# A change to a kernel

A Trainium2 kernel in raw Bass. Each change is traced through the code before it is run; then its result is given, and at the end why.

## The inputs

From the reference program:

~~~python
D_MODEL = 1024
BATCH = 1
SEQ = 1024
DEPTH = 1
GLA_HEADS = 4
GLA_KEY_DIM = D_MODEL // 2
GLA_VALUE_DIM = D_MODEL
GLA_HEAD_K = GLA_KEY_DIM // GLA_HEADS
GLA_HEAD_V = GLA_VALUE_DIM // GLA_HEADS
GATE_RANK = 16
GATE_NORMALIZER = 16.0
CHUNK = 64
POOL_GROUPS = 4
POOL_WIDTH = D_MODEL // 2
POOL_GROUP_W = POOL_WIDTH // POOL_GROUPS
POOL_OUT_GROUP_W = D_MODEL // POOL_GROUPS
POOL_WINDOWS = (2, 4, 8, 16)
N_BRANCHES = 2
D_FF = -(-8 * D_MODEL // (3 * 256)) * 256
IN_WIDTH = 2 * GLA_KEY_DIM + 2 * GLA_VALUE_DIM + 2 * GATE_RANK + POOL_WIDTH + N_BRANCHES * D_MODEL
EPS = 1e-6
ML_HEADS = 4
ML_QK = 64
ML_V = 128
ML_CONV = 4
ML_CHUNK = 64
MLA_HEADS = 8
MLA_NOPE = 64
MLA_ROPE = 32
MLA_V = 64
MLA_Q_RANK = 256
MLA_KV_RANK = 128
ROPE_THETA = 10000.0
Q_BLOCK = 128
D_FF_2 = 4 * D_MODEL
ML_WIDTH = ML_HEADS * ML_V
MLA_WIDTH = MLA_HEADS * MLA_V
MIX_WIDTH = ML_WIDTH + MLA_WIDTH
QK_COLS = 2 * ML_HEADS * ML_QK
GATE_COLS = 2 * ML_HEADS
_drawn_inputs = setup_inputs
def setup_inputs(seed=0):
    out = dict(first_inputs(seed))
    for name, value in second_inputs(seed + 1).items():
        if name != "x":
            out[name + "_2"] = value
    return out
def setup_inputs(seed=0):
    import zlib
    import numpy as np
    out = dict(_drawn_inputs(seed))
    spreads = {}
    factors = {'b_decay_fwd': 3.6,
     'b_decay_bwd': 3.493,
     'conv_b_2': 23.009,
     'q_norm_2': 6.955,
     'kv_norm_2': 4.3,
     'ml_head_norm_2': 8.0}
    for name, (base, spread) in spreads.items():
        noise = np.random.default_rng([zlib.crc32(name.encode()), seed]).standard_normal(out[name].shape)
        drawn = base * np.exp(spread * noise) if base else spread * noise
        out[name] = jnp.asarray(drawn.astype(out[name].dtype))
    for name, factor in factors.items():
        out[name] = (out[name] * factor).astype(out[name].dtype)
    return out
~~~

## The kernel

This version passes the check below. Parts that the changes do not touch are left out, as marked.

~~~python
import itertools
from contextlib import ExitStack
import concourse.bass as bass
from concourse import mybir
ALU = mybir.AluOpType
ACT = mybir.ActivationFunctionType
AX = mybir.AxisListType
F32 = mybir.dt.float32
F32R = mybir.dt.float32r
I32 = mybir.dt.int32
BF16 = mybir.dt.bfloat16
P = 128
# ... lines 13 to 15 left out
HALF = 512
EPS = 1e-6
GH = 4
C = T // P
# ... lines 20 to 164 left out
def two_block_kernel(nc, A, out):
# ... lines 166 to 191 left out
    with ctx:
        def sb(name, shape, dt=F32, c=ctx):
            return c.enter_context(nc.sbuf_tensor(name, shape, dt))
        S = {n: ctx.enter_context(nc.semaphore(n)) for n in SEMS}
        for n in PAIRED:
            S[n] = [ctx.enter_context(nc.semaphore(f"{n}{i}")) for i in range(2)]
        for n, (earlier, _) in {**LATER, **LATER_PAIRED}.items():
# ... lines 199 to 214 left out
        PS = [ctx.enter_context(nc.psum_tensor(f"ps{i}", [P, T], F32)) for i in range(4)]
# ... lines 216 to 223 left out
        ones = sb("ones", [P, P])
# ... lines 225 to 227 left out
        small = sb("small", [P, 64])
        emcol = sb("emcol", [P, 32])
# ... lines 230 to 233 left out
        def tok(i):
            return bytok[:, i * C:(i + 1) * C].rearrange("p (c o) -> p c o", o=1)
        def by_tile(t):
            return t.rearrange("p (c t) -> p c t", c=C)
# ... lines 238 to 257 left out
        m2hi = sb("m2hi", [P, KT, T], F32R, s_m2)
        m2lo = sb("m2lo", [P, KT, T], F32R, s_m2)
# ... lines 260 to 267 left out
        with ExitStack() as s:
# ... lines 269 to 271 left out
            wsum = sb("wsum", [P, T], F32, s)
# ... lines 273 to 321 left out
        def load_unit(sp, u, src, nk=KT, parts=None):
# ... lines 323 to 337 left out
        def split_head(pool, h, i):
            u, nk, s = head_unit(h, i)
            r, hi, lo = raw[:, u.par, s], whi[:, u.par, s], wlo[:, u.par, s]
# ... lines 341 to 353 left out
        def split_unit(pool, u, nk=KT):
            n = nk * P
            r, h, lo = raw[:, u.par, 0:n], whi[:, u.par, 0:n], wlo[:, u.par, 0:n]
# ... lines 357 to 370 left out
        def mm_unit(pe, u, xhi, xlo, nk=KT, wait_k=None, pair=None, to=None, ks=None, w=None, begin=True, end=True,
# ... lines 372 to 379 left out
            hi, lo = w or (whi[:, u.par, :], wlo[:, u.par, :])
            for k in ks:
# ... lines 382 to 384 left out
                for n, (w, x) in enumerate(((w_h, xhi), (w_h, xlo), (w_l, xhi))):
                    for b in halves:
                        mm = pe.matmul(out[:, b * HALF:(b + 1) * HALF], w,
# ... lines 388 to 397 left out
        def norm_add(dve, name, k, src=None):
# ... lines 399 to 409 left out
        def sum_tokens(pe, pair, tiles):
            for c in range(C):
                for k, src in enumerate(tiles):
                    mm = pe.matmul(PS[pair][:, c * P:(c + 1) * P], src[:, c * P:(c + 1) * P], ones[:, :],
                                   start=(k == 0), stop=(k == len(tiles) - 1))
            return mm
        def spread_tokens(pe, pair, diagonal):
            for b in range(2):
                mm = pe.matmul(PS[pair][:, b * HALF:(b + 1) * HALF], ones[:, :],
# ... lines 419 to 470 left out
        def store_dve(dve, u, first, before, pair=None):
# ... lines 472 to 639 left out
        def gla_pe(pe):
            pe.wait_ge(S["gla_loaded"], 48)
            pe.wait_ge(S["unit_out"][1], MID0 // 2)
            def z(h, d):
# ... lines 644 to 647 left out
                for b in range(2):
                    mm = pe.matmul(PS[3 - 2 * d][:, b * HALF:(b + 1) * HALF], wup[:, d, h * P:(h + 1) * P],
# ... lines 650 to 666 left out
            def scores(h, d):
# ... lines 668 to 674 left out
                for c in range(C):
                    mm = pe.matmul(PS[1][:, c * P:(c + 1) * P], ks[:, c * P:(c + 1) * P],
# ... lines 677 to 687 left out
            def keys_values(h, d):
                pe.wait_ge(S["kdtok_ready"], 2 * h + d + 1)
                for i, c in enumerate(order(d)[:C - 1]):
                    mm = pe.matmul(PS[3 - i // 4][:, i % 4 * 256:(i % 4 + 1) * 256], kdtok[:, c, :],
# ... lines 692 to 695 left out
            def output(h):
# ... lines 697 to 699 left out
                for e in range(2):
                    for c in range(C):
# ... lines 702 to 707 left out
                        for i, (w, x) in enumerate(terms):
                            mm = pe.matmul(o, w, x, start=(i == 0), stop=(i == len(terms) - 1))
                    mm.then_inc(S["o_ready"], 1)
            def square_sum(h):
                pe.wait_ge(S["o_norm"], 4 * h + 1)
                if h < GH - 1:
                    pe.wait_ge(S["z_min"], 2 * h + 3)
                    pe.wait_ge(S["z_log"], 6 * h + 7)
                sum_tokens(pe, 3, [mn]).then_inc(S["o_sum"], 1)
# ... lines 717 to 750 left out
        def low_o(dve, k):
# ... lines 752 to 754 left out
            if k == 5:
                dve.wait_ge(S["o_lo"], O_ORDER.index(7) + 1)
# ... lines 757 to 760 left out
        def gla_act(act):
# ... lines 762 to 766 left out
            def gate_log(h, d):
# ... lines 768 to 774 left out
                act.activation(lt[:, :], lt[:, :], ACT.Exp, scale=-1.0).then_inc(S["z_log"], 1)
                act.wait_ge(S["z_log"], 3 * n + 2)
                act.activation(lt[:, :], lt[:, :], ACT.Ln, bias=1.0).then_inc(S["z_log"], 1)
            for h in range(GH):
                for d in range(2):
# ... lines 780 to 782 left out
                    for i, (ready, src, scale) in enumerate(
# ... lines 784 to 790 left out
                        act.activation(Ering[m % 2], src[:, :], ACT.Exp, scale=scale).then_inc(S["e_ready"], 1)
# ... lines 792 to 827 left out
        def gla_dve(dve):
# ... lines 829 to 860 left out
            for h in range(GH):
                for d in range(2):
# ... lines 863 to 912 left out
                    for i in range(C - 1):
# ... lines 914 to 918 left out
                        if i == 0:
                            ins = dve.tensor_copy(St[:, d, od[1], :], kv)
                        else:
                            dve.wait_ge(S["state_step"], (C - 1) * n + i)
                            ins = dve.scalar_tensor_tensor(
                                out=St[:, d, od[i + 1], :], in0=St[:, d, od[i], :],
                                scalar=small[:, 40 + od[i]:41 + od[i]], in1=kv, op0=ALU.mult, op1=ALU.add)
                        ins.then_inc(S["state_step"], 1)
# ... lines 927 to 938 left out
                dve.reciprocal(tok(0), tok(0)).then_inc(S["o_norm"], 1)
# ... lines 940 to 987 left out
        def merge_pe(pe):
            def ya(j):
# ... lines 990 to 994 left out
                mm_unit(pe, u, m2hi, m2lo, to=ya_bank(j), ks=O_ORDER if j == 0 else None,
                        wait_k=(lambda k: pe.wait_ge(S["o_lo"], O_ORDER.index(k) + 1)) if j == 0 else None)
            def yb(j):
# ... lines 998 to 1005 left out
                for b in range(2):
                    mm = pe.matmul(yb_bank(j)[:, b * HALF:(b + 1) * HALF],
                                   wpool[:, j // 2, j % 2 * P:(j % 2 + 1) * P],
                                   pooled[:, b * HALF:(b + 1) * HALF], start=True, stop=True)
                mm.then_inc(S["yb_ready"], 1)
# ... lines 1011 to 1031 left out
        def merge_dve(dve):
# ... lines 1033 to 1039 left out
            def pool(g):
# ... lines 1041 to 1058 left out
                for n, (t, count) in enumerate(edges):
                    ins = dve.scalar_tensor_tensor(out=pooled[:, t:t + 1], in0=pooled[:, t:t + 1],
                                                   scalar=1.0 / count, in1=ub[:, t:t + 1],
                                                   op0=ALU.mult, op1=ALU.subtract)
                ins.then_inc(S["pooled_ready"], 1)
# ... lines 1064 to 1127 left out
        def wo_act(act):
            for k in range(KT):
# ... lines 1130 to 1141 left out
                act.activation(stage[:, 1, :], acc[:, k, :], ACT.Square).then_inc(S["sq_done"], 1)
# ... lines 1143 to 1279 left out
        def f1_pe(pe):
# ... lines 1281 to 1285 left out
            for c in range(C):
                mm = pe.matmul(SUMS1[:, c, :], ssq[:, c * P:(c + 1) * P], ones[:, 0:P // 2], start=True, stop=True)
            mm.then_inc(S["norm_sum"], 1)
            product(pe, 3)
            pe.wait_ge(S["norm_mean"], 3 * (NORM_AT["ffn"] + 1))
            for b in range(2):
                mm = pe.matmul(SPREAD1[b], ones[:, :], ssq[:, b * HALF:(b + 1) * HALF], start=True, stop=True)
            mm.then_inc(S["norm_sum"], 1)
# ... lines 1294 to 1377 left out
        def mean1_dve(dve):
            n = NORM_AT["ffn"] + 1
            dve.wait_ge(S["norm_sum"], 2 * n - 1)
            dve.tensor_scalar(tok(0), SUMS1[:, :, 0:1], 1.0 / D, EPS, ALU.mult, ALU.add).then_inc(S["norm_mean"], 1)
            dve.wait_ge(S["norm_mean"], 3 * n - 2)
            dve.reciprocal(tok(0), tok(0)).then_inc(S["norm_mean"], 1)
# ... lines 1384 to 1457 left out
        def fin_squares(act, n):
# ... lines 1459 to 1461 left out
            act.activation(sqa[:, :], acc[:, k, :], ACT.Square).then_inc(S["sq_done"], 1)
            act.wait_ge(S["fin_done"], n)
            act.activation(sqb_[:, :], acc[:, k, :], ACT.Square, scale=col("norm_final", k))\
# ... lines 1465 to 1499 left out
        def in2_weights_pool(pool, i):
            u = Step(U_IN2 + i)
            if i == 0:
                pool.wait_ge(S["w_landed"][u.par], u.landed())
                pool.tensor_tensor(whi_in2[:, :], raw_in2[:, :], ones[:, 0:1].to_broadcast([P, KT * P]), ALU.mult)\
# ... lines 1505 to 1512 left out
        def fin_pe(pe):
            pe.wait_ge(S["sq_added"], SQ_BASE["final"] + KT)
            sum_tokens(pe, 2, [ssqA]).then_inc(S["norm_sum"], 1)
            pe.wait_ge(S["fin_done"], KT)
            sum_tokens(pe, 3, [ssqB]).then_inc(S["norm_sum"], 1)
# ... lines 1518 to 1523 left out
        def fin_means(dve):
            norm_mean(dve, "final", KT)
            dve.wait_ge(S["norm_sum"], 2 * NORM_AT["final"] + 2)
            dve.scalar_tensor_tensor(out=tok(1), in0=by_tile(PS[3][:, :])[:, :, 0:1], scalar=1.0 / D,
                                     in1=tok(0), op0=ALU.mult, op1=ALU.mult).then_inc(S["fin_done"], 1)
            dve.wait_ge(S["fin_done"], KT + 1)
            dve.tensor_scalar(tok(1), tok(1), EPS, None, ALU.add).then_inc(S["fin_done"], 1)
            dve.wait_ge(S["fin_done"], KT + 2)
            dve.reciprocal(tok(1), tok(1)).then_inc(S["fin_done"], 1)
            dve.wait_ge(S["fin_done"], KT + 3)
            dve.tensor_tensor(tok(1), tok(1), tok(0), ALU.mult).then_inc(S["norm_mean"], 1)
# ... lines 1535 to 1585 left out
        def in2_pe(pe):
            pe.wait_ge(*count("s_post", posted(P1_LAST - 1, "12")))
            for j in range(N_IN2):
                if j == 0:
                    mm_unit(pe, Step(U_IN2), g1hi, g1lo, ks=FIN, w=(whi_in2, wlo_in2), wait_k=lambda k:
                            pe.wait_ge(S["lo_ready"], OPERAND["mix2"] + FIN.index(k) + 1))
# ... lines 1592 to 1604 left out
                if j == 9:
                    pe.wait_ge(S["side_sq"], KT + 3)
                    sum_tokens(pe, 3, [lat_s[:, 0, :], lat_s[:, 1, :]]).then_inc(S["lat_sum"], 1)
                    sum_tokens(pe, 2, [lat_s[:, 2, :]]).then_inc(S["lat_sum"], 1)
# ... lines 1609 to 1612 left out
        def in2_act(act):
            for j in range(N_IN2):
# ... lines 1615 to 1620 left out
                if j == 8:
                    act.wait_ge(S["am_t"], 1)
                    act.activation(acol, PS[2][:, 0:32], ACT.Copy)
                    act.activation(emcol[:, :], PS[2][:, 32:64], ACT.Exp, scale=-1.0)
                    act.wait_ge(S["lat_loaded"], 32)
                    for k in range(3):
                        act.activation(lat_s[:, k, :], lat[:, k, :], ACT.Square).then_inc(S["side_sq"], 1)
# ... lines 1628 to 1634 left out
                if j == 12:
                    for k in range(3):
                        act.wait_ge(S["lat_normed"], k + 1)
                        gain = col("q_norm_2", k) if k < 2 else col("kv_norm_2", 0)
                        act.activation(m2hi[:, k, :], lat[:, k, :], ACT.Copy, scale=gain)\
# ... lines 1640 to 1646 left out
        def in2_dve(dve):
            dve.wait_ge(S["rstd_ready"], NORM_AT["mix2"] + 1)
            for j in range(N_IN2):
# ... lines 1650 to 1669 left out
                if j == 13:
                    for k in range(3):
                        gain = col("q_norm_2", k) if k < 2 else col("kv_norm_2", 0)
                        dve.wait_ge(S["latent_hi"], k + 1)
                        dve.scalar_tensor_tensor(out=m2lo[:, k, :], in0=lat[:, k, :], scalar=gain,
                                                 in1=m2hi[:, k, :].bitcast(F32), op0=ALU.mult,
# ... lines 1676 to 1681 left out
        acol = small[:, 0:32]
# ... lines 1683 to 1686 left out
        ptab = small[:, 36:39]
# ... lines 1688 to 1712 left out
        def lat_means(dve):
            for i, n in enumerate((2, 1)):
                dve.wait_ge(S["lat_sum"], i + 1)
                dve.tensor_scalar(tok(i), by_tile(PS[3 - i][:, :])[:, :, 0:1], 1.0 / (n * P), EPS,
                                  ALU.mult, ALU.add).then_inc(S["lat_mean"], 1)
                dve.wait_ge(S["lat_mean"], 3 * i + 1)
                dve.reciprocal(tok(i), tok(i)).then_inc(S["lat_mean"], 1)
# ... lines 1720 to 1730 left out
        def gates_sp(sp):
# ... lines 1732 to 1737 left out
            sp.dma_start(small[0:4, 60:61], A["b_gates_2"][:, 0:4].rearrange("a h -> h a"))\
              .then_inc(S["gates_loaded"], 16)
            sp.dma_start(small[0:4, 61:62], A["b_gates_2"][:, 4:8].rearrange("a h -> h a"))\
# ... lines 1741 to 1746 left out
        def gates_act(act):
            act.wait_ge(S["gates_loaded"], 64)
            bf = small[0:4, 61:62]
            act.activation(lf, fz, ACT.Abs, bias=bf).then_inc(S["f_log"], 1)
            act.wait_ge(S["f_log"], 1)
            act.activation(lf, lf, ACT.Exp, scale=-1.0).then_inc(S["f_log"], 1)
            act.wait_ge(S["f_log"], 2)
            act.activation(lf, lf, ACT.Ln, bias=1.0).then_inc(S["f_log"], 1)
        def gates_dve(dve):
            dve.wait_ge(S["gates_loaded"], 64)
            bi, bf = small[0:4, 60:61], small[0:4, 61:62]
# ... lines 1758 to 1809 left out
                    sp.wait_ge(S["ang_step"], 14)
                    sp.dma_start(kT[RO, :, :], KROPE.rearrange("p (o t) -> p o t", o=1).to_broadcast([32, 8, T]))\
                      .then_inc(S["kr_copied"], 16)
        def mla_pool(pool):
# ... lines 1814 to 1820 stand in the diff
            act.wait_ge(S["vh_t"], h + 1)
            act.activation(Vt[:, :, h, :], turned_values(h).rearrange("p (c e) -> p c e", c=C), ACT.Copy)\
               .then_inc(S["vh_tok"], 1)
        def mla_act(act):
            act.wait_ge(S["unit_done"], U_QKV)
            act.wait_ge(S["cs_moved"], 1)
            for h in range(8):
                uq, uk = Step(U_QKV + 2 * h), Step(U_QKV + 2 * h + 1)
                if h == 3:
# ... lines 1830 to 1835 stand in the diff
                    act.wait_ge(S["vh_t"], h)
                act.activation(VTH[RP, :], PS[uk.par][RP, :], ACT.Copy).then_inc(S["unit_out"][uk.par], 1)
                if h:
                    vt_act(act, h - 1)
            vt_act(act, 7)
            for n, (h, i) in enumerate(NQ):
# ... lines 1842 to 1845 left out
                act.activation(x4[:, n % 2, 0:N], PS[n % 2][:, 0:N], ACT.Exp, bias=sm(n, 1), scale=QK_SCALE,
# ... lines 1847 to 1856 left out
        def sm(n, what):
            c = 40 + 5 * (n % 2) + what
            return small[:, c:c + 1]
        def pt_copy(act, n):
            N = (NQ[n][1] + 1) * P
            act.wait_ge(S["pt_ready"], n + 1)
            if n >= 2:
                act.wait_ge(S["pv_ready"], n - 1)
# ... lines 1865 to 1868 left out
        def mixa(act, q):
            k, t, bank = half_of(q)
            act.wait_ge(S["pv_ready"], 16 * (q // 2) + (12, 16)[q % 2])
            act.activation(m2hi[:, k, t], bank, ACT.Copy).then_inc(S["mixa_hi"], 1)
        def mixa_low(dve, q):
            k, t, bank = half_of(q)
            dve.wait_ge(S["mixa_hi"], q + 1)
            dve.tensor_tensor(m2lo[:, k, t], bank, m2hi[:, k, t].bitcast(F32), ALU.subtract)\
               .then_inc(S["mixa_lo"], 1)
        def mla_dve(dve):
# ... lines 1879 to 1882 left out
            for h in range(8):
# ... lines 1884 to 1886 left out
                if h:
                    dve.wait_ge(S["q_rope"], h)
# ... lines 1889 to 1895 left out
                dve.tensor_tensor(qT[RO, h, :], qT[RO, h, :], x4[RO, 1, :], ALU.add).then_inc(S["q_rope"], 1)
# ... lines 1897 to 1903 left out
            for n, (h, i) in enumerate(NQ):
# ... lines 1905 to 1916 left out
                if 54 <= n < 58:
                    mask_dve(dve, n - 54)
                if 52 <= n < 60 and n % 4 in (0, 1):
                    head_lo(dve, (n - 52) // 4, n % 2)
            normalise(63)
        def mla_pe(pe):
# ... lines 1923 to 1934 left out
            for h in range(8):
                if h == 1:
                    pe.wait_ge(S["lat_rstd"], 2)
                mm_unit(pe, Step(U_QKV + 2 * h), m2hi, m2lo, 2, to=q_bank(h), back=-2 if h else -1,
# ... lines 1939 to 1941 left out
                mm_unit(pe, Step(U_QKV + 2 * h + 1), m2hi[:, 2:3, :], m2lo[:, 2:3, :], 1, w=head_weights(h, 1))
            def scores(n):
                h, i = NQ[n]
                N = (i + 1) * P
                if i == 0:
                    pe.wait_ge(S["q_rope"], h + 1)
                if n >= 2:
                    pe.wait_ge(S["p_ready"], n - 1)
                for b in range(0, N, HALF):
                    w = min(HALF, N - b)
                    mm = pe.matmul(PS[n % 2][:, b:b + w], qT[0:96, h, i * P:(i + 1) * P],
                                   kT[0:96, h, b:b + w], start=True, stop=True)
                mm.then_inc(S["s_ready"], 1)
# ... lines 1955 to 1961 left out
            def values(n):
# ... lines 1963 to 1969 left out
                for j in range(i + 1):
                    mm = pe.matmul(o, Vt[:, j, h, :], x4[:, 2 + n % 2, j * P:(j + 1) * P], start=(j == 0), stop=(j == i))
                mm.then_inc(S["pv_ready"], 1)
# ... lines 1973 to 1990 left out
        NS = 4 * C
        hn, sqb, vTm = acc[:, 0, :], acc[:, 2, :], acc[:, 3, :]
        omT = [acc[:, 4, :], acc[:, 5, :]]
        HS = 11
        def om_sp(sp, h):
            if h:
                sp.wait_ge(S["om_sig"], h)
            if h >= 2:
                sp.wait_ge(S["h_step"], HS * (h - 1))
            sp.dma_start(omT[h % 2], proj2[(8 + h) * P:(9 + h) * P, :]).then_inc(S["om_loaded"], 16)
        head_q = [stage[:, 0, :], ssq[:, :]] + [at(f"head_q{h}", [P, T], kb)[:, :] for h, kb in ((2, 179.5), (3, 187.5))]
        head_k = [stage[:, 1, :], rstd[:, :]] + [at(f"head_k{h}", [P, T], kb)[:, :] for h, kb in ((2, 183.5), (3, 191.5))]
        q_parts = [at("q_parts0", [P, T], 4, F32R)[:, :], m2hi[:, 3, :], at("q_parts2", [P, T], 56, F32R)[:, :],
                   at("q_parts3", [P, T], 195.5, F32R)[:, :]]
        k_high = [m2hi[:, 2, :], m2lo[:, 3, :], at("k_high2", [P, T], 64, F32R)[:, :],
                  at("k_high3", [P, T], 199.5, F32R)[:, :]]
        k_low = [at(f"k_low{h}", [P, T], kb, F32R) for h, kb in enumerate((60, 68, 183.5, 191.5))]
        UP, DOWN = slice(0, 64), slice(64, 128)
        def head_load(sp, h):
            for half in (UP, DOWN):
                sp.dma_start(head_q[h][half, :], mq_d[h * 64:(h + 1) * 64, :]).then_inc(S["qk_back"], 16)
                sp.dma_start(head_k[h][half, :], mq_d[2 * P + h * 64:2 * P + (h + 1) * 64, :])\
                  .then_inc(S["qk_back"], 16)
        def head_hi(act, h, i):
            if i == 0:
                act.wait_ge(S["qk_back"], 64 * max(h + 1, 2))
            if h == 2:
                act.wait_ge(*count("qk_low", 4))
            act.activation((q_parts, k_high)[i][h], (head_q, head_k)[i][h], ACT.Copy)\
               .then_inc(count("qk_high", 0)[0], 1)
        def head_lo(dve, h, i):
# ... lines 2022 to 2030 stand in the diff
            for h in range(2):
                head_load(sp, h)
            sp.wait_ge(S["s_ready"], 32)
            sp.dma_start(vTm, proj2[4 * P:5 * P, :]).then_inc(S["mv_loaded"], 16)
            for n in range(NS):
# ... lines 2036 to 2040 left out
                sp.dma_start(erow[n % ER][:, J * P:T],
                             r_d[J * 4 + h:J * 4 + h + 1, J * P:T].to_broadcast([P, T - J * P]))\
                  .then_inc(S["r_bc_loaded"][n % ER], 16)
# ... lines 2044 to 2058 stand in the diff
            act.wait_ge(S["mv_t"], h + 1)
            if h >= 2:
                act.wait_ge(S["ho_ready"], C * (h - 1))
            act.activation(vtok2[:, h % 2, :, :], turned_at(h)[:, :].rearrange("p (c e) -> p c e", c=C), ACT.Copy)\
               .then_inc(S["mv_tok"], 1)
        def gate_act(act, h):
            act.wait_ge(S["om_loaded"], 16 * (h + 1))
# ... lines 2066 to 2073 stand in the diff
        def high_act(act, h):
            act.wait_ge(S["h_step"], HS * h + 11)
            act.activation(m2hi[:, h, :], hn, ACT.Copy).then_inc(S["mixm_hi"], 1)
        ER = 6
        erow = [ering[:, i, :] for i in range(4)] + [acc[:, 6, :], acc[:, 7, :]]
        def mask_dve(dve, n):
            J = n % C
            dve.wait_ge(S["r_bc_loaded"][n % ER],
                        16 * (n // ER + 1) + (0 if n % ER < 4 else ROWS_LATER[n % ER - 4][1]))
            blk = erow[n % ER][:, J * P:(J + 1) * P]
            dve.scalar_tensor_tensor(out=blk, in0=maskb[:, :], scalar=-BIG, in1=blk, op0=ALU.mult, op1=ALU.add)\
               .then_inc(S["w_ready"], 1)
        def log_weight_act(act, n):
            h, J = n // C, n % C
            act.wait_ge(S["w_ready"], n + 1)
            act.activation(erow[n % ER][:, J * P:T], erow[n % ER][:, J * P:T], ACT.Exp,
                           bias=acol[:, 4 * J + h:4 * J + h + 1]).then_inc(S["st_exp"], 1)
        def mlstm_act(act):
            vtok_act(act, 0)
            mixa(act, 7)
            for n in range(NS):
                h, J = n // C, n % C
                if 4 <= n + 2 < NS:
                    log_weight_act(act, n + 2)
                if h and J == 0:
                    num_act(act, h - 1)
# ... lines 2100 to 2113 stand in the diff
            def add(n):
                h, J = n // C, n % C
                pool.wait_ge(S["st_w"], n + 1)
                if n == 0:
                    pool.wait_ge(S["pv_ready"], 64)
                if J == 0:
                    if h:
                        pool.wait_ge(S["den_ready"], h)
                    pool.tensor_tensor(wsum[:, :], Wt[:, n % 3, :], ones[:, 0:1].to_broadcast([P, T]), ALU.mult)\
                        .then_inc(S["w_summed"], 1)
                else:
                    pool.wait_ge(S["w_summed"], n)
                    pool.tensor_tensor(wsum[:, J * P:T], wsum[:, J * P:T], Wt[:, n % 3, J * P:T], ALU.add)\
                        .then_inc(S["w_summed"], 1)
# ... lines 2128 to 2134 stand in the diff
                if step == 1:
                    dve.wait_ge(S["den_ready"], h + 1)
                    ins = dve.scalar_tensor_tensor(out=tok(0), in0=den, scalar=-1.0, in1=em,
                                                   op0=ALU.mult, op1=ALU.max)
                if step == 2:
                    ins = dve.tensor_tensor(tok(0), den, tok(0), ALU.max)
# ... lines 2141 to 2150 stand in the diff
                if step == 7:
# ... lines 2152 to 2158 stand in the diff
                    dve.wait_ge(S["num_copied"], h + 1)
                    dve.wait_ge(S["hsq_sum"], 2 * h + 2)
                    ins = dve.tensor_tensor(hn, PS[3][:, :], hn, ALU.mult)
                if step == 11:
                    dve.wait_ge(S["om_sig"], h + 1)
                    ins = dve.scalar_tensor_tensor(out=hn, in0=hn, scalar=col("ml_head_norm_2", h),
                                                   in1=omT[h % 2], op0=ALU.mult, op1=ALU.mult)
# ... lines 2166 to 2173 stand in the diff
                s = slice(J * P, T)
                dve.wait_ge(S["st_exp"], n + 1)
                dve.wait_ge(S["st_ready"], n + 1)
                if n == 2:
                    dve.wait_ge(S["pv_ready"], 64)
                if n >= 3:
                    dve.wait_ge(S["ho_ready"], n - 2)
                    dve.wait_ge(S["w_summed"], n - 2)
# ... lines 2182 to 2200 stand in the diff
            outputs(dve, 3, 1, HS)
            low_dve(dve, 3)
        def turn_v(pe, h):
            pe.wait_ge(S["mv_loaded"], 16 * (h + 1))
# ... lines 2205 to 2208 left out
            if h >= 2:
                pe.wait_ge(S["h_step"], HS * (h - 2) + 10)
# ... lines 2211 to 2213 left out
        def weight_scores(pe, n):
# ... lines 2215 to 2219 left out
            if n == 1:
                pe.wait_ge(S["mv_tok"], 1)
            if n >= 2:
                pe.wait_ge(S["st_w"], n - 1)
            b = slice(J * P, (J + 1) * P)
            parts = [(a, e) for a, e in ((J * P, HALF), (max(J * P, HALF), T)) if a < e]
            for a, e in parts:
                pe.matmul(PS[n % 2][:, a:e], k_high[h][:, b], q_parts[h][:, a:e], start=True, stop=False)
# ... lines 2228 to 2237 stand in the diff
        def mlstm_pe(pe):
            def numerator(n):
                h, J = n // C, n % C
                pe.wait_ge(S["st_w"], n + 1)
                if J == 0:
                    pe.wait_ge(S["mv_tok"], h + 1)
                    if h:
                        pe.wait_ge(S["num_copied"], h)
                for a, b in ((J * P, HALF), (max(J * P, HALF), T)):
                    if a < b:
                        mm = pe.matmul(PS[2][:, a:b], vtok2[:, h % 2, J, :], Wt[:, n % 3, a:b],
                                       start=(J == 0), stop=(J == b // P - 1), skip_group_check=True)
# ... lines 2250 to 2264 stand in the diff
                    turn_v(pe, h + 1)
# ... lines 2266 to 2273 stand in the diff
        PM = ("post_mix", "post_mix_b")
        G3 = "norm_pre_mlp_2"
        xrh = [at("x_back_first", [P, KT, HALF], R0 + 112), at("x_back_last", [P, KT, HALF], R0 + 96)]
        sq_ring = [[at(f"sq_first{i}", [P, HALF], R0 + 128 + 2 * i) for i in range(2)],
# ... lines 2278 to 2282 left out
        def wo2_sp(sp):
            sp.wait_ge(S["st_ready"], NS)
            sp.dma_start(xrh[0][:, :, :], tile_of(x2_d, 0, KT)[:, :, HT[0]]).then_inc(S["x_back"][0], 16)
            for n, (j, t) in enumerate(TILES2):
# ... lines 2287 to 2289 left out
                if n == 3:
                    sp.wait_ge(S["den_ready"], 4)
                    sp.dma_start(xrh[1][:, :, :], tile_of(x2_d, 0, KT)[:, :, HT[1]]).then_inc(S["x_back"][1], 16)
        def wo2_pe(pe):
            def late(k):
                if k < 4:
                    pe.wait_ge(S["mixm_lo"], k + 1)
                if k == 6:
                    square_sum(pe, 3)
                if k == 1:
                    scale_out(pe, 3)
            def late2(k):
                if k < 4:
                    pe.wait_ge(S["mixm_lo"], k + 1)
# ... lines 2304 to 2316 left out
            pe.wait_ge(S["st_w"], NS)
            pe.wait_ge(S["mixa_lo"], 8)
            mm_unit(pe, first, m2hi, m2lo, ks=(4, 5, 6, 7, 0, 1, 2), wait_k=late, end=False)
            mm_unit(pe, second, m2hi, m2lo, ks=(4, 5, 6, 7), end=False)
            mm_unit(pe, first, m2hi, m2lo, ks=(3,), wait_k=late2, begin=False)
            mm_unit(pe, second, m2hi, m2lo, ks=(0, 1, 2, 3), begin=False)
            for n in range(2, len(TILES2)):
                j, t = TILES2[n]
                mm_unit(pe, Step(U_WO2 + n), m2hi, m2lo, halves=(t,), wait_k=between[n] if n in between else None)
# ... lines 2326 to 2331 left out
        def half_sum(pe, t):
            m = SQ_BASE[PM[t]] + (KT, KT - 2)[t] - 1
            for i, src in enumerate((ssq[:, HT[t]], stage[:, m % 2, 0:HALF])):
                pe.wait_ge(*((S["sq_added"], m), (S["sq_done"], m + 1))[i])
                for c in range(4):
                    mm = pe.matmul(PS[2][:, (4 * t + c) * P:(4 * t + c + 1) * P], src[:, c * P:(c + 1) * P], ones[:, :],
                                   start=(i == 0 and c == 0), stop=(i == 1), skip_group_check=True)
                    if i == 1 and c == 2:
                        mm.then_inc(S["norm_sum"], 1)
            mm.then_inc(S["sq_added"], 1)
        def half_spread(pe, t):
            pe.wait_ge(S["norm_mean"], 3 * (NORM_AT[PM[t]] + 1))
            pe.matmul(PS[2][:, HT[t]], ones[:, :], ssq[:, HT[t]], start=True, stop=True).then_inc(S["norm_sum"], 1)
        def square_sum3(pe, t, n):
# ... lines 2346 to 2348 left out
            src = sq_ring[t][n % 2]
            for c in range(4):
                mm = pe.matmul(PS[2][:, (4 * t + c) * P:(4 * t + c + 1) * P], src[:, c * P:(c + 1) * P], ones[:, :],
                               start=(n == 0 and c == 0), stop=(n == KT - 1), skip_group_check=True)
            mm.then_inc(S["norm_sum"] if (t, n) == (1, KT - 1) else count("x3_summed", 0)[0], 1)
# ... lines 2354 to 2363 left out
        def wo2_act(act):
            def tile(n):
# ... lines 2366 to 2373 left out
                else:
                    m = SQ_BASE[PM[t]] + (j, j - 2)[t]
                    act.wait_ge(S["sq_added"], m - 1)
                    act.activation(stage[:, m % 2, 0:HALF], PS[u.par][:, HT[t]], ACT.Square).then_inc(S["sq_done"], 1)
# ... lines 2378 to 2390 left out
            def squares(t, n):
# ... lines 2392 to 2395 left out
                act.activation(sq_ring[t][n % 2][:, :], acc[:, XO[t][n], HT[t]], ACT.Square)\
# ... lines 2397 to 2445 left out
        def wo2_dve(dve):
# ... lines 2447 to 2452 left out
            def mean(t):
# ... lines 2454 to 2457 left out
                dve.tensor_scalar(tok(0)[:, c, :], by_tile(PS[2][:, :])[:, c, 0:1], 1.0 / D, EPS, ALU.mult, ALU.add)\
                   .then_inc(S["norm_mean"], 1)
                dve.wait_ge(S["norm_mean"], 3 * n - 2)
                dve.reciprocal(tok(0)[:, c, :], tok(0)[:, c, :]).then_inc(S["norm_mean"], 1)
                dve.wait_ge(S["norm_mean"], 3 * n - 1)
                dve.tensor_tensor(by_tile(ssq[:, :])[:, c, :],
                                  ident[:, :].rearrange("p (o t) -> p o t", o=1).to_broadcast([P, 4, P]),
                                  tok(0)[:, c, :].to_broadcast([P, 4, P]), ALU.mult).then_inc(S["norm_mean"], 1)
# ... lines 2466 to 2491 left out
            def sum34(i, k):
                dve.wait_ge(*count2("t_made", 8))
                if i == 0:
                    ins = dve.tensor_tensor(t_of(2, k), first_block[:, k, :], t_of(1, k), ALU.subtract)
                else:
                    ins = dve.scalar_tensor_tensor(out=t_of(5, k), in0=acc[:, 4 + k, HT[0]], scalar=col(G3, 4 + k),
                                                   in1=t_of(1, k), op0=ALU.mult, op1=ALU.subtract)
                ins.then_inc(S["t_made"], 1)
# ... lines 2500 to 2652 left out
        def operand_ready(pe, p, r):
            w = version(p)
            if w:
                pe.wait_ge(*count("op_lo", 7 * (w - 1) + LOW_ORDER[w].index(r) + 1))
# ... lines 2657 to 2660 left out
            elif p > P2:
                pe.wait_ge(*count2("t_lo", PARTED.index(r) + 1))
# ... lines 2663 to 2666 left out
        def product_fp32(pe, m):
# ... lines 2668 to 2684 left out
            for k in range(n):
                mm = pe.matmul(bank(p, r), wt[:, k * P:(k + 1) * P], x[:, k, :], start=(k == 0 and r not in (4, 5)),
                               stop=(k == n - 1), skip_group_check=r in (4, 5))
            mm.then_inc(S["s_product"], 1)
# ... lines 2689 to 2698 left out
        def parted_lo(dve, r):
            dve.wait_ge(*count("s_product", done(P2, r)))
            dve.wait_ge(*count2("t_hi", PARTED.index(r) + 1))
            dve.tensor_tensor(lo_of(P2, r)[:, :, :], fresh_of(P2, r)[:, :, :], hi_of(P2, r)[:, :, :].bitcast(F32),
                              ALU.subtract).then_inc(S["t_lo"], 1)
        def product(pe, m):
# ... lines 2705 to 2716 left out
            hi, lo = hi_of(p, r), lo_of(p, r)
            for k in range(n):
                wh, wl = wshi[ring(m)][:, k * P:(k + 1) * P], wslo[ring(m)][:, k * P:(k + 1) * P]
                for i, (w, x) in enumerate(((wh, hi), (wh, lo), (wl, hi))):
                    mm = pe.matmul(out, w, x[:, k, :], start=(k == 0 and i == 0 and r < 4), stop=(k == n - 1 and i == 2),
                                   skip_group_check=r >= 4)
            mm.then_inc(S["s_product"], 1)
# ... lines 2724 to 2872 left out
        def f2_pe(pe):
# ... lines 2874 to 2887 left out
            for m in range(M2 + 7, N_SEQ):
# ... lines 2889 to 2892 left out
                if m in (N_SEQ - 6, N_SEQ - 5, N_SEQ - 3):
                    n = 2 * (N_SEQ - 6, N_SEQ - 5, N_SEQ - 3).index(m)
# ... lines 2895 to 2901 left out
        def square_act(act, p, which):
# ... lines 2903 to 2908 left out
            act.activation(b, b, ACT.Square).then_inc(S["h_square"], 1)
# ... lines 2910 to 2988 left out
        def output_dve(dve, p):
# ... lines 2990 to 2995 left out
            def pre(tile, half, src, what):
                dve.wait_ge(*count("s_post", posted(p, what)))
                a = acc[:, tile, half]
                dve.tensor_tensor(a, a, src[:, :], ALU.add).then_inc(S["s_pre"], 1)
# ... lines 3000 to 3075 left out
        TURNS = [n for pair in OUT2[:3] for n in pair]
        POST = SQ_BASE["post_mlp"]
        def end_squares(act, p):
            t = p - N_PAIR + 4
            act.wait_ge(*count("s_post", posted(p, "12")))
            for i, k in enumerate(OUT2[t]):
                m = POST + 2 * t + i
                act.wait_ge(S["sq_added"], m - 1)
                act.activation(sqe[:, m % 2, :], acc[:, k, :], ACT.Square).then_inc(S["sq_done"], 1)
# ... lines 3085 to 3088 left out
        def end_adds(dve, p):
            for i in range(2):
# ... lines 3091 to 3093 left out
                if m == POST:
                    ins = dve.tensor_copy(ssqe[:, :], sqe[:, m % 2, :])
                else:
                    ins = dve.tensor_tensor(ssqe[:, :], ssqe[:, :], sqe[:, m % 2, :], ALU.add)
                ins.then_inc(S["sq_added"], 1)
        def end_turn(pe, n):
# ... lines 3100 to 3104 left out
            src = acc[:, TURNS[n], :]
# ... lines 3106 to 3120 left out
        def end_block_square(act, i):
# ... lines 3122 to 3124 left out
            act.activation(block_square(i), acc[:, k, HT[h]], ACT.Square).then_inc(S["sq_done"], 1)
# ... lines 3126 to 3156 left out
        def end_sum(pe, h):
            pe.wait_ge(S["sq_added"], POST + 8)
            pe.wait_ge(*count("s_post", posted(P2_LAST, "11")))
            for n, src in enumerate((ssqe[:, HT[h]], block_square(2 + h))):
                if n:
                    pe.wait_ge(S["sq_done"], POST + 9 + h)
                for c in range(4):
                    mm = pe.matmul(PS[2][:, (4 * h + c) * P:(4 * h + c + 1) * P], src[:, c * P:(c + 1) * P], ones[:, :],
                                   start=(n == 0 and c == 0), stop=(n == 1), skip_group_check=True)
            mm.then_inc(S["norm_sum"], 1)
# ... lines 3167 to 3323 left out
~~~

## The check

Each version is built for the chip and then run in the instruction-level simulator with its race detector on. The run must end, and the outputs must be finite and agree with the reference within bounds. A version can fail by a data race, a semaphore race, a deadlock, NaN or inf, wrong values, a read of memory that it has not written, or a refusal by the build. The simulator fills memory that was never written with NaN and refuses most reads of bytes that still belong to an earlier tile. The race detector takes semaphore waits and drains, with what follows from them, as order. Queue order serves between TensorE's matmuls and transposes, except in the row-tile case below; on another engine it does not order a compute instruction's write after an earlier compute instruction's read, whatever the distance. It also counts as data races, when nothing orders them, two engines on one PSUM bank and 32-partition quadrant, reads included; two matmuls from different row tiles of one tiling mode into one bank and quadrant; and two Pool instructions in which different Q7 cores both read or both write the same 16 partitions, the cores being counted from each operand's start partition. A wait on an engine's compute instruction covers its earlier compute instructions. Most reads of SBUF or PSUM bytes last written under another tensor's name are refused, padding included.

## Change 1, to the kernel above

~~~diff
--- before.py
+++ after.py
@@ -1814,7 +1814,7 @@
             for h in range(8):
                 for i in range(2):
                     split_head(pool, h, i)
-            pool.wait_ge(S["q_rope"], 8)
+            pool.wait_ge(S["pv_ready"], 8)
         def turned_values(h):
             return PS[3][:, h % 2 * HALF:h % 2 * HALF + HALF]
         def vt_act(act, h):
@@ -1830,6 +1830,8 @@
                     act.wait_ge(S["mq_stored"], 64)
                 act.wait_ge(S["unit_done"], uq.times(1, 1))
                 act.activation(qT[NOPE, h, :], q_bank(h)[NOPE, :], ACT.Copy).then_inc(S["q_copied"], 1)
+                if h == 7:
+                    act.activation(small[:, 44:45], ones[:, 0:1], ACT.Exp)
                 act.wait_ge(S["unit_done"], uk.times(1, 1))
                 act.activation(kT[NOPE, h, :], PS[uk.par][NOPE, :], ACT.Copy)
                 if h:
@@ -2022,9 +2024,11 @@
             dve.wait_ge(*count("qk_high", 2 * h + i + 1))
             if i == 0:
                 q = q_parts[h][DOWN, :]
-                ins = dve.tensor_tensor(q, head_q[h][DOWN, :], q.bitcast(F32), ALU.subtract)
+                lo, x, hi = q, head_q[h][DOWN, :], q
             else:
-                ins = dve.tensor_tensor(k_low[h][UP, :], head_k[h][UP, :], k_high[h][UP, :].bitcast(F32), ALU.subtract)
+                lo, x, hi = k_low[h][UP, :], head_k[h][UP, :], k_high[h][UP, :]
+            ins = dve.scalar_tensor_tensor(out=lo, in0=x, scalar=1.0, in1=hi.bitcast(F32),
+                                           op0=ALU.mult, op1=ALU.subtract)
             ins.then_inc(count("qk_low", 0)[0], 1)
         def mlstm_sp(sp):
             sp.wait_ge(S["mq_stored"], 64)
@@ -2044,15 +2048,14 @@
                 if J == 3 and h < 3:
                     sp.wait_ge(S["mv_t"], h + 1)
                     sp.dma_start(vTm, proj2[(5 + h) * P:(6 + h) * P, :]).then_inc(S["mv_loaded"], 16)
-                if n == 3:
+                if n == 5:
                     sp.wait_ge(S["pv_ready"], 64)
-                    om_sp(sp, 0)
-                    head_load(sp, 2)
-                if n == 12:
-                    sp.wait_ge(S["qk_back"], 64 * 3)
-                    head_load(sp, 3)
-                if J == 7 and h < 3:
-                    om_sp(sp, h + 1)
+                if n in (7, 14):
+                    if n == 14:
+                        sp.wait_ge(S["qk_back"], 64 * 3)
+                    head_load(sp, 2 + n // 14)
+                if n in (6, 16, 24, 31):
+                    om_sp(sp, (6, 16, 24, 31).index(n))
         def turned_at(h):
             return PS[3] if h else PS[1]
         def vtok_act(act, h):
@@ -2066,8 +2069,9 @@
             act.activation(omT[h % 2], omT[h % 2], ACT.Sigmoid).then_inc(S["om_sig"], 1)
         def num_act(act, h):
             act.wait_ge(S["ho_ready"], C * (h + 1))
-            act.activation(sqb, PS[2][:, :], ACT.Square).then_inc(S["h_sq"], 1)
             act.activation(hn, PS[2][:, :], ACT.Copy).then_inc(S["num_copied"], 1)
+            act.wait_ge(S["num_copied"], h + 1)
+            act.activation(sqb, hn, ACT.Square).then_inc(S["h_sq"], 1)
         def root_act(act, h):
             act.wait_ge(S["h_step"], HS * h + 7)
             act.activation(tok(2), tok(2), ACT.Sqrt).then_inc(S["h_rstd"], 1)
@@ -2100,14 +2104,15 @@
                 if n in (9, 17):
                     for i in range(2):
                         head_hi(act, 2 + n // 17, i)
-                if J == 2:
-                    gate_act(act, h)
                 if h and J == 2:
                     root_act(act, h - 1)
+                    gate_act(act, h - 1)
                 if h and J == 5:
                     high_act(act, h - 1)
                 if J == 7 and h < 3:
                     vtok_act(act, h + 1)
+                if n == NS - 2:
+                    gate_act(act, 3)
             for part in (num_act, root_act, high_act):
                 part(act, 3)
         def mlstm_pool(pool):
@@ -2128,7 +2133,7 @@
             for n in range(NS):
                 add(n)
         def outputs(dve, h, first, last):
-            den, em = by_tile(PS[3][:, :])[:, :, 0:1], emcol[:, h:32:4].rearrange("p (c o) -> p c o", o=1)
+            den, em = column_sums(0), emcol[:, h:32:4].rearrange("p (c o) -> p c o", o=1)
             for step in range(first, last + 1):
                 if step > 1:
                     dve.wait_ge(S["h_step"], HS * h + step - 1)
@@ -2141,10 +2146,11 @@
                 if step == 3:
                     ins = dve.reciprocal(tok(0), tok(0))
                 if step == 4:
-                    ins = dve.tensor_tensor(tok(1), tok(0), tok(0), ALU.mult)
+                    ins = dve.scalar_tensor_tensor(out=tok(1), in0=tok(0), scalar=1.0, in1=tok(0),
+                                                   op0=ALU.mult, op1=ALU.mult)
                 if step == 5:
                     dve.wait_ge(S["hsq_sum"], 2 * h + 1)
-                    ins = dve.scalar_tensor_tensor(out=tok(2), in0=den, scalar=1.0 / P, in1=tok(1),
+                    ins = dve.scalar_tensor_tensor(out=tok(2), in0=column_sums(1), scalar=1.0 / P, in1=tok(1),
                                                    op0=ALU.mult, op1=ALU.mult)
                 if step == 6:
                     ins = dve.tensor_scalar(tok(2), tok(2), EPS, None, ALU.add)
@@ -2152,7 +2158,8 @@
                     ins = dve.reciprocal(tok(2), tok(2))
                 if step == 8:
                     dve.wait_ge(S["h_rstd"], h + 1)
-                    ins = dve.tensor_tensor(tok(0), tok(0), tok(2), ALU.mult)
+                    ins = dve.scalar_tensor_tensor(out=tok(0), in0=tok(0), scalar=1.0, in1=tok(2),
+                                                   op0=ALU.mult, op1=ALU.mult)
                 if step == 9:
                     ins = diagonal(dve, sqb, 0)
                 if step == 10:
@@ -2166,8 +2173,8 @@
                 ins.then_inc(S["h_step"], 1)
         def low_dve(dve, h):
             dve.wait_ge(S["mixm_hi"], h + 1)
-            dve.tensor_tensor(m2lo[:, h, :], hn, m2hi[:, h, :].bitcast(F32), ALU.subtract)\
-               .then_inc(S["mixm_lo"], 1)
+            dve.scalar_tensor_tensor(out=m2lo[:, h, :], in0=hn, scalar=1.0, in1=m2hi[:, h, :].bitcast(F32),
+                                     op0=ALU.mult, op1=ALU.subtract).then_inc(S["mixm_lo"], 1)
         def mlstm_dve(dve):
             for n in range(NS):
                 h, J = n // C, n % C
@@ -2182,19 +2189,17 @@
                 dve.scalar_tensor_tensor(out=Wt[:, n % 3, s], in0=PS[n % 2][:, s], scalar=0.125,
                                          in1=erow[n % ER][:, s], op0=ALU.mult, op1=ALU.mult)\
                    .then_inc(S["st_w"], 1)
-                if 4 <= n + 3 < NS:
-                    mask_dve(dve, n + 3)
+                if 4 <= n + 2 < NS:
+                    mask_dve(dve, n + 2)
                 if n == 1:
                     mixa_low(dve, 7)
-                if h and J == 0:
-                    outputs(dve, h - 1, 1, 4)
                 if h and J == 1:
-                    outputs(dve, h - 1, 5, 7)
-                if h and J == 2:
+                    outputs(dve, h - 1, 1, 7)
+                if h in (1, 2) and J in (2, 4):
+                    head_lo(dve, h + 1, J // 4)
+                if h and J == 3:
                     outputs(dve, h - 1, 8, 9)
-                if h in (1, 2) and J in (3, 5):
-                    head_lo(dve, h + 1, J // 5)
-                if h and J == 4:
+                if h and J == 5:
                     outputs(dve, h - 1, 10, 11)
                 if h and J == 6:
                     low_dve(dve, h - 1)
@@ -2228,10 +2233,16 @@
             for a, e in parts:
                 mm = pe.matmul(PS[n % 2][:, a:e], k_low[h][UP, b], q_parts[h][UP, a:e], start=False, stop=True)
             mm.then_inc(S["st_ready"], 1)
+        def column_sums(i):
+            return PS[1][:, i * C:(i + 1) * C].rearrange("p (c o) -> p c o", o=1)
+        def sum_columns(pe, i, src):
+            for c in range(C):
+                mm = pe.matmul(column_sums(i)[:, c, :], src[:, c * P:(c + 1) * P], ones[:, 0:1],
+                               start=(c == 0), stop=True, skip_group_check=True)
+            return mm
         def square_sum(pe, h):
             pe.wait_ge(S["h_sq"], h + 1)
-            pe.wait_ge(S["h_step"], HS * h + 2)
-            sum_tokens(pe, 3, [sqb]).then_inc(S["hsq_sum"], 1)
+            sum_columns(pe, 1, sqb).then_inc(S["hsq_sum"], 1)
         def scale_out(pe, h):
             pe.wait_ge(S["h_step"], HS * h + 9)
             spread_tokens(pe, 3, sqb).then_inc(S["hsq_sum"], 1)
@@ -2250,15 +2261,10 @@
                 mm.then_inc(S["ho_ready"], 1)
             def denominator(h):
                 pe.wait_ge(S["w_summed"], C * (h + 1))
-                pe.wait_ge(S["mv_tok"], min(h + 2, 4))
-                if h == 3:
-                    pe.wait_ge(S["h_step"], HS * 2 + 10)
-                sum_tokens(pe, 3, [wsum]).then_inc(S["den_ready"], 1)
+                sum_columns(pe, 0, wsum).then_inc(S["den_ready"], 1)
             weight_scores(pe, 1)
             for n in range(NS):
                 h, J = n // C, n % C
-                if h and J == 1:
-                    square_sum(pe, h - 1)
                 if h and J == 4:
                     scale_out(pe, h - 1)
                 if J == 6 and h < 3:
@@ -2266,8 +2272,10 @@
                 numerator(n)
                 if n + 2 < NS:
                     weight_scores(pe, n + 2)
-                if J == C - 1:
-                    denominator(h)
+                if h and J == 0:
+                    denominator(h - 1)
+                    square_sum(pe, h - 1)
+            denominator(3)
         HT = (slice(0, HALF), slice(HALF, T))
         XO = ((0, 1, 2, 3, 4, 5, 6, 7), (0, 4, 1, 5, 2, 6, 3, 7))
         TILES2 = [(j, None) for j in range(2)] + [(j, t) for t in range(2) for j in range(2, KT)]
~~~

### Trace

1. The diff, hunk by hunk.
   - `mla_pool`: the last wait moves from `q_rope` 8 to `pv_ready` 8.
   - `mla_act`: a dummy Exp into `small[:, 44:45]`.
   - `head_lo`: the same operands through `scalar_tensor_tensor`.
   - `mlstm_sp`: the pv wait moves from n=3 to n=5, head loads to n=7 and 14, om loads to n=6, 16, 24, 31.
   - `num_act`: copies PS[2] to `hn`, then squares `hn`.
   - `mlstm_act`: `gate_act(h-1)` follows `root_act(h-1)`; `gate_act(3)` at n=30.
   - `outputs`: `den` and the squares are read from `column_sums`, and three products change form.
   - `low_dve`: changed form.
   - `mlstm_dve`: mask two ahead; `outputs` 1..7 at J=1, 8..9 at J=3, 10..11 at J=5; `head_lo` at J=2, 4.
   - New `column_sums` and `sum_columns` in `PS[1][:, 0:16]`; `square_sum` uses them and drops its `h_step` wait.
   - `mlstm_pe`: `denominator(h-1)` and `square_sum(h-1)` move to the end of trip J=0, and `denominator(3)` follows the loop.

2. Dummy Exp. `ones` exists long before. `small[:, 44:45]` is `sm(0, 4)` by `c = 40 + 5 * (n % 2) + what`. Column 44 may also be a gate or GLA column; who uses it at that time stands in lines left out. No finding rests on it.

3. Operand legality. `scalar_tensor_tensor` with scalar 1.0 and op1 subtract gives x*1 - hi, the old value. Step 5 reads one PSUM tensor, `column_sums(1)`, and `tok(1)` from SBUF. Step 1 reads one PSUM tensor and `emcol`. This respects the limit of one PSUM tensor input on VectorE that the Trainium skill's PSUM page gives. Shapes: `PS[1][:, 0:8]` rearranged to [P, 8, 1] matches `tok(i)`. Each matmul has 128 stationary columns and a one-column moving operand, so token t of tile c lands on partition t, column c, as before.

4. Accumulate flags. `start=(c == 0), stop=True`: c=0 clears the bits of bank 0 of PS[1]; c=1..7 find clear bits and overwrite. `square_sum` then clears again, but the denominator data stay, since only bits are cleared. The score group in that bank, columns 128:512 of n=8h+1, is already finished when the sums are issued. The values hold.

5. Which scores live in PS[1]? `weight_scores` writes `PS[n % 2][:, a:e]` from a=J*128. In PS[1], J=1 writes 128:512 and 512:1024, J=3 writes 384:512 and 512:1024, while J=5 and 7 touch only the second bank. The sums are in 0:16, so their bytes are disjoint from the J=1 scores. PS[1] is 4 KiB per partition, thus two banks, and columns 0:512 are one bank. The check counts a bank and quadrant, not bytes.

6. By hand at h=1. PE trip 7 issues `weight_scores(9)`, raising `st_ready` to 10. PE trip 8: `numerator(8)` waits `st_w` 9 and `num_copied` 1; `weight_scores(10)` waits `st_w` 9; `denominator(0)` waits `w_summed` 8; `square_sum(0)` waits `h_sq` 1. These write PS[1] bank 0 on all four quadrants.
   DVE trip 9 reads `PS[n % 2][:, s]` = PS[1][:, 128:1024] and waits `st_exp` 10, `st_ready` 10, `ho_ready` 7, `w_summed` 7. Is either side ordered after the other? PE never waits `st_w` 10 before the sums: the highest is 9. DVE trip 9 does not wait `den_ready` or `hsq_sum` before its read.

7. An indirect order could come through ACT or Pool. `st_exp` 10 comes from `log_weight_act(9)` in ACT trip 7, which needs `w_ready` 10 from `mask_dve(9)` in DVE trip 7; neither follows the sums. `w_summed` 7 is `add(6)`. Only `add(8)` waits `den_ready` 1, and that reaches DVE at trip 11, which waits `w_summed` 9. In the other direction, `w_summed` 8 needs `st_w` 8, and `h_sq` 1 needs `ho_ready` 8, hence `st_w` 8. The DVE read of trip 9 and the PE writes of `denominator(0)` share a bank with no order. The PSUM page says this raises a collision even on disjoint columns. The same happens at h=2 and 3.

8. The other side of the same bank. After raising `st_w` to 10, DVE trip 9 runs `outputs(dve, 0, 1, 7)`, whose early steps read `PS[1][:, 0:8]` and whose step 5 reads 8:16. PE trip 9 issues `weight_scores(11)` with J=3, writing PS[1][:, 384:512]; its printed wait is `st_w` 10. That count is reached before the `outputs` reads, and no printed wait asks for `h_step` 5. Lines 2215 to 2219 are left out and might order this pair, so it is weaker than step 7. They cannot order step 7's DVE read unless they wait on `st_w` 10 or on another signal that follows that read, and `weight_scores(10)` waiting for `st_w` 10 would contradict the two-ahead pipeline and its own printed `n - 1`.

9. Deadlock check on the moved work. ACT trip 10 runs `root_act(0)`, needing `h_step` 7 from DVE trip 9, whose inputs are the sums of PE trip 8. `gate_act(0)` needs the om load of SP n=6. SP n=16 waits `om_sig` 1 from ACT trip 10. SP n=31 waits `om_sig` 3 (ACT trip 26) and `h_step` 22 (DVE trip 21); ACT trip 30 then gates head 3. PE trip 12 waits `h_step` 9 from DVE trip 11. Pool `add(8)` waits `den_ready` 1 from PE trip 8. No cycle is visible.

10. Mask distance. DVE trip 2 masks row 4, and ACT trip 2 exponentiates it before DVE trip 4 needs `st_exp` 5. DVE trip 29 masks row 31. All rows stay covered.

11. `num_act`: the square waits `num_copied` h+1 and reads `hn`. `hn` is the same tensor as before, and `low_dve(h-1)` read its older value at J=6; the prior chain through later `st_w`, `ho_ready` covers it.

12. SP: rows 4 and 5 go into `acc[:, 6, :]` and `acc[:, 7, :]`; the pv wait now stands after row 5's load rather than at n=3. Whether other waits cover those tiles is in lines 2036 to 2040, left out.

13. Tail: `square_sum(3)` now writes PS[1] inside `mm_unit(first, ...)` at k=6. If `first` had odd parity, its open sum would be overwritten. The parity is in lines left out, so nothing is claimed.

14. Weighing: the pair of step 7 is unordered on every schedule, fully in printed lines, and met at the first head change, before any output can be compared. No hang is seen. The forecast is a data race on the first bank of PS[1], TensorE writing column sums against VectorE reading the scores of n=9.

Verdict before the run: it fails with a data race (chance of passing: 8 in 100).

### Result

The version failed with a data race.

~~~text
PsumBankConflict: PSUM bank conflict (core 0): PE WRITE(ps1) and the earlier DVE READ(ps1) both use PSUM bank 2, partitions 0-31, and nothing orders them: the earlier instruction is DVE instruction #1392 and engine PE is only synchronized with DVE instructions through #1391.
Prior Instruction I-22306 : DVE TensorScalarPtr wait:S[w_summed]>=7 out=[dt.float32@Wt_set+128:[[3072, 128], [1, 896]]] in=[dt.float32@ps1_set+128:[[1024, 128], [1, 896]], 0.125, dt.float32@ering_set+3200:[[4096, 128], [1, 896]]] op0=AluOpType.mult reverse0=False op1=AluOpType.mult reverse1=False apply_transpose=False is_tensor_scalar_addr=False is_scalar_tensor_tensor=True is_tensor_tensor_scan=False negate_second_output=False  update:S[st_w]++1
Current Instruction I-14855 :  PE Matmult wait:S[w_summed]>=8 out=[dt.float32@ps1_set:[[1024, 128], [1, 1]]] in=[dt.float32@ones_set:[[128, 128], [1, 1]], dt.float32@wsum_set:[[1024, 128], [1, 128]]] start_tensor_calc=True stop_tensor_calc=True tile_size=(128, 128) tile_position=(0, 0) 
~~~

## Trying a fix

Step 7's fault: DVE #1392 is trip 9's score read, PE reaches only #1391, and `denominator(0)` writes `ps1`. PE needs `st_w` 10. The same bank is open in step 8, and between `outputs` steps 1 and 2 and `square_sum`, whose `h_step` wait was dropped.

~~~diff
--- before.py
+++ after.py
@@ -2140,4 +2140,5 @@
                 if step == 1:
                     dve.wait_ge(S["den_ready"], h + 1)
+                    dve.wait_ge(S["hsq_sum"], 2 * h + 1)
                     ins = dve.scalar_tensor_tensor(out=tok(0), in0=den, scalar=-1.0, in1=em,
                                                    op0=ALU.mult, op1=ALU.max)
@@ -2271,7 +2272,10 @@
                     turn_v(pe, h + 1)
                 numerator(n)
+                if h and J == 1:
+                    pe.wait_ge(S["h_step"], HS * (h - 1) + 5)
                 if n + 2 < NS:
                     weight_scores(pe, n + 2)
                 if h and J == 0:
+                    pe.wait_ge(S["st_w"], n + 2)
                     denominator(h - 1)
                     square_sum(pe, h - 1)
~~~

The sums now follow trip 9's read, DVE reads them only after both have landed, and `weight_scores(11)` follows step 5. No cycle appears: trip 9's read needs only `st_ready` 10 from PE trip 7, and the `outputs` steps up to 7 need only trip 8's sums. The remaining risk is the tail, where `first` must lie outside PS[1]; its parity is in left-out lines. A pass is more likely than not. Chance of passing: 77 in 100.

The patched version passed the check.

The pass shows the three waits suffice together in the simulator; no hunk was tested alone, and the patched version was not run on a chip. The `st_w` wait orders the reported pair; the other two waits order pairs that no run reported. The sums stay in `PS[1]`. Given up are the overlap of the sums with trip 9's score read, of `outputs` steps 1 to 4 with `square_sum`, and of `weight_scores(11)` with steps 1 to 5. "needs only `st_ready` 10" is false: row 9 also waits `st_exp` 10, `ho_ready` 7 and `w_summed` 7.

## Why change 1 failed

The rule is in the check and the Trainium skill's PSUM page: two engines' accesses to one bank and quadrant must be ordered, even for disjoint columns. Before the change the sums went to `PS[3]`, outside the banks of the scores, and `square_sum` waited for `h_step` `HS * h + 2`, so it followed the two steps that read the denominator.

A chip can be harmed when the accesses overlap in time: by the PSUM page a TensorE write with a VectorE read raises `PSUM_COLLISION`, status 1004, and the reader mostly gets wrong data. How often they would overlap was not measured.

The trace in hindsight. The forecast was right. Step 6 decided it, with the bank argument of step 5.

Step 7 is false in "Only `add(8)` waits `den_ready` 1": `outputs(dve, 0, 1, 7)` waits for it too, in DVE trip 9. That wait stands after the row 9 read, so the race remains. Step 1 miscounts the products of `outputs` that change form: there are two, in steps 4 and 8, while step 5 changes only its source. Nothing rests on it.

Step 8's pair, `weight_scores(11)` against the reads of `outputs`, was never reported by a run. The patched version orders it with a wait of its own, so whether lines 2215 to 2219 would have done so stays open. The trace missed the pair of `square_sum` and `outputs` steps 1 and 2, though it noted the dropped `h_step` wait.

Steps 2, 12 and 13 rested on left-out lines. The patched version's pass settles the doubts of steps 2, 9, 12 and 13 for the simulator, since it keeps the sums in `PS[1]` and all those lines.

To carry over. When small PSUM results are moved into a buffer that another pipeline alternates through, check each engine's wait counts against every access to that 2 KiB bank, the reads of the results included, not only against the bytes.
